# A change to a kernel

A Trainium2 kernel in Tile for eight cores. Each change is traced through the code before it is run; then its result is given, and at the end why.

## The inputs

From the reference program:

~~~python
D_MODEL = 1024
BATCH = 1
SEQ = 512
DEPTH = 1
CHUNK = 64
Q_BLOCK = 128
PLE_DIM = 256
EPS = 1e-6
NEG_INF = -1e30
MLA_HEADS = 8
MLA_Q_RANK = 256
MLA_KV_RANK = 128
MLA_NOPE = 64
MLA_ROPE = 32
MLA_QK = MLA_NOPE + MLA_ROPE
MLA_V = 64
ROPE_THETA = 10000.0
DIFF_HEADS = 4
DIFF_QK = 64
DIFF_V = 2 * DIFF_QK
MIX_WIDTH = MLA_HEADS * MLA_V + DIFF_HEADS * DIFF_V
NUM_BUCKETS = 32
MAX_DISTANCE = 1024
D_FF = 2816
CONV_WIDTH = 3
OFF_Q_LAT = 0
OFF_KV_LAT = OFF_Q_LAT + MLA_Q_RANK
OFF_K_ROPE = OFF_KV_LAT + MLA_KV_RANK
OFF_DIFF_Q = OFF_K_ROPE + MLA_ROPE
OFF_DIFF_K = OFF_DIFF_Q + DIFF_HEADS * 2 * DIFF_QK
OFF_DIFF_V = OFF_DIFF_K + DIFF_HEADS * 2 * DIFF_QK
IN_COLS = OFF_DIFF_V + DIFF_HEADS * DIFF_V
kernel_name = 'hybrid_mla_diffattn_convffn_ple'
~~~

The reference program's inputs, by name, type and shape, before any split over the cores:

~~~text
x: bfloat16 [1, 512, 1024]
p: bfloat16 [1, 1, 512, 256]
attn_norm_g: bfloat16 [1, 1024]
w_in: bfloat16 [1, 1024, 1952]
q_lat_norm_g: bfloat16 [1, 256]
w_uq: bfloat16 [1, 256, 768]
kv_lat_norm_g: bfloat16 [1, 128]
w_ukv: bfloat16 [1, 128, 1024]
mla_q_norm_g: bfloat16 [1, 96]
mla_k_norm_g: bfloat16 [1, 96]
diff_q_norm_g: bfloat16 [1, 64]
diff_k_norm_g: bfloat16 [1, 64]
lambda_q1: bfloat16 [1, 64]
lambda_k1: bfloat16 [1, 64]
lambda_q2: bfloat16 [1, 64]
lambda_k2: bfloat16 [1, 64]
diff_out_norm_g: bfloat16 [1, 128]
rel_bias: bfloat16 [32, 4]
w_out: bfloat16 [1, 1024, 1024]
ffn_norm_g: bfloat16 [1, 1024]
w_gate: bfloat16 [1, 1024, 2816]
w_up: bfloat16 [1, 1024, 2816]
conv_w: bfloat16 [1, 3, 2816]
conv_b: bfloat16 [1, 2816]
w_down: bfloat16 [1, 2816, 1024]
ple_norm_g: bfloat16 [1, 1024]
w_ple_gate: bfloat16 [1, 1024, 1024]
w_ple_proj: bfloat16 [1, 256, 1024]
~~~

## The kernel

This version passes the check below.

~~~python
import math
import numpy as np
import concourse.bass as bass
from concourse import mybir
from concourse.libnrt import PhysicalAddress
from concourse.replica_groups import get_dma_mask_from_physical, logical_to_physical_core_id
G8 = [list(range(8))]
BF = mybir.dt.bfloat16
F32 = mybir.dt.float32
F16 = mybir.dt.float16
A = mybir.ActivationFunctionType
O = mybir.AluOpType
X = mybir.AxisListType.X
AX = ("core_a", "core_b", "hbm")
PAIR = ("core_a", "core_b")
EPS = 1e-6
SY = mybir.DependencyInfo(mybir.DependencyClass.Sync, mybir.DependencyReason.DATA)
NS = mybir.DependencyInfo(mybir.DependencyClass.NoSync, mybir.DependencyReason.DATA)
NEG = -1e30
LAM_INIT = 0.2
BW = 736
XS = 1.0 / 16
def input_shard_spec():
    return {
        "p": (None, None, AX, None),
        "w_uq": (None, None, PAIR),
        "w_ukv": (None, None, PAIR),
        "rel_bias": (None, PAIR),
        "w_gate": (None, None, AX),
        "w_up": (None, None, AX),
        "conv_w": (None, None, AX),
        "conv_b": (None, AX),
        "w_down": (None, AX, None),
    }
def _bucket(rel):
    nb, me = 16, 8
    n = np.abs(rel)
    nf = np.maximum(n, 1).astype(np.float32)
    large = me + (np.log(nf / np.float32(me)) / np.float32(math.log(1024 / me)) * np.float32(nb - me)).astype(np.int32)
    large = np.minimum(large, nb - 1)
    return (rel > 0).astype(np.int32) * nb + np.where(n < me, n, large)
def _consts():
    ident = np.eye(128, dtype=np.float32)
    anti = ident[::-1].copy()
    i = np.arange(128)
    pair = (i[:, None] % 64 == i[None, :] % 64).astype(np.float32)
    blk = (i[:, None] // 64 == i[None, :] // 64).astype(np.float32)
    mask = np.zeros((128, 256), np.float32)
    for pp in range(128):
        mask[pp, (4 - pp // 32) * 64:] = NEG
    inv = np.float32(10000.0) ** (-np.arange(16, dtype=np.float32) / np.float32(16))
    def cs(pos):
        ang = pos.astype(np.float32)[..., None] * inv
        c, s = np.cos(ang), np.sin(ang)
        return np.concatenate([c, c, -s, s], axis=-1).astype(np.float32)
    kt = cs(np.arange(512).reshape(4, 128).T).reshape(128, 256)
    qt = []
    for par in range(2):
        qpos = np.stack([256 * u + 64 * (i // 32) + 32 * par + i % 32 for u in range(2)], axis=1)
        qt.append(cs(qpos).reshape(128, 128))
    oh = np.zeros((2, 32, BW), np.float32)
    for par in range(2):
        rel = np.arange(BW) - 479 - 32 * par
        ok = np.abs(rel) <= 511
        oh[par, _bucket(np.clip(rel, -511, 511)), np.arange(BW)] = ok
    bf = np.concatenate([anti, blk, mask], axis=1)
    return ident, bf, pair, kt, np.stack(qt), oh
def kernel(tc, ins, outs):
    import contextlib
    import ml_dtypes
    nc = tc.nc
    v, s, g, pe, sp = nc.vector, nc.scalar, nc.gpsimd, nc.tensor, nc.sync
    c_id, c_bf, c_pair, c_kt, c_qt, c_oh = _consts()
    bf16 = ml_dtypes.bfloat16
    c_id = nc.inline_tensor(c_id.astype(bf16), name="c_id")
    c_bf = nc.inline_tensor(c_bf.astype(bf16), name="c_bf")
    c_pair = nc.inline_tensor(c_pair, name="c_pair")
    c_kt = nc.inline_tensor(c_kt, name="c_kt")
    c_qt = nc.inline_tensor(c_qt, name="c_qt")
    c_oh = nc.inline_tensor(c_oh.astype(bf16), name="c_oh")
    s.preload_act_table_set("natural_log_exp_and_others")
    with contextlib.ExitStack() as st:
        W = st.enter_context(tc.sbuf_pool(name="w", bufs=1))
        R2 = st.enter_context(tc.sbuf_pool(name="rot", bufs=3))
        PS = st.enter_context(tc.psum_pool(name="ps", bufs=1))
        def nosync(a, b):
            tc.add_manual_dep(a.ins, b.ins.name, NS, reason="order")
        def T(name, shape, dt=BF, tag=None):
            return W.tile(shape, dt, name=name, tag=tag or name)
        def bank(name, slot, dt=F32):
            return PS.tile([128, 512 if dt == F32 else 1024], dt, name=name, tag="bank%d" % slot)
        def warm(n, slot, after=None, N=512):
            w = bank("warm", slot)
            with tc.high_priority(offset=-3000):
                for _ in range(n):
                    m_ = pe.matmul(w[:, 0:N], lhsT=wz[:, 0:128], rhs=wz[:, 0:N], start=True, stop=True)
                    if after is not None:
                        nosync(m_, after)
        x2d = ins["x"][0]
        w_in = ins["w_in"][0].rearrange("(k p) c -> p k c", p=128)
        identt = T("ident", [128, 128])
        sp.dma_start(out=identt[:], in_=c_id[:])
        ident = identt[:]
        x_sb = [T("x_sb%d" % t, [128, 1024], tag="A%d" % t) for t in range(4)]
        for t in range(2):
            sp.dma_start(out=x_sb[t][:], in_=x2d[128 * t:128 * t + 128, :])
        vp1 = T("vp1", [8, 128])
        s.dma_start(out=vp1[:], in_=ins["attn_norm_g"][0].rearrange("(k p) -> k p", p=128))
        pid = sp.partition_id()
        par = sp.snap(pid & 1)
        hj = sp.snap((pid >> 1) & 3)
        for t in range(2, 4):
            sp.dma_start(out=x_sb[t][:], in_=x2d[128 * t:128 * t + 128, :])
        def rows(name, n):
            return ins[name][0].rearrange("(k p) -> k p", p=128) if n > 1 else ins[name][0].unsqueeze(0)
        vp2 = T("vp2", [6, 128])
        g.dma_start(out=vp2[0:2, :], in_=rows("q_lat_norm_g", 2))
        g.dma_start(out=vp2[2:3, :], in_=rows("kv_lat_norm_g", 1))
        rb = T("rb", [32, 1])
        g.dma_start(out=rb[:], in_=ins["rel_bias"][:, :])
        g.dma_start(out=vp2[3:4, :], in_=rows("diff_out_norm_g", 1))
        g.dma_start(out=vp2[4:5, :].rearrange("p (h d) -> p h d", h=2), in_=ins["diff_q_norm_g"][0:1, :].unsqueeze(1).to_broadcast([1, 2, 64]))
        g.dma_start(out=vp2[5:6, :].rearrange("p (h d) -> p h d", h=2), in_=ins["diff_k_norm_g"][0:1, :].unsqueeze(1).to_broadcast([1, 2, 64]))
        ohs = T("ohs", [32, BW])
        sp.dma_start(out=ohs[:], in_=c_oh[bass.ds(par, 1)].rearrange("a b c -> (a b) c"))
        w_lat = [T("w_lat%d" % h, [128, 4, 416]) for h in range(2)]
        wv = T("wv", [128, 8, 128])
        wk = T("wk", [128, 8, 128])
        wq = T("wq", [128, 8, 128])
        for h in range(2):
            sp.dma_start(out=w_lat[h][:], in_=w_in[:, 4 * h:4 * h + 4, 0:416])
        w_ukv = T("w_ukv", [128, 256])
        w_uq = T("w_uq", [128, 2, 192])
        sp.dma_start(out=w_ukv[:], in_=ins["w_ukv"][0])
        sp.dma_start(out=w_uq[:], in_=ins["w_uq"][0].rearrange("(k p) c -> p k c", p=128))
        ktab = T("ktab", [128, 256], F32)
        sp.dma_start(out=ktab[:], in_=c_kt[:])
        qtab = T("qtab", [128, 128], F32)
        sp.dma_start(out=qtab[:], in_=c_qt[bass.ds(par, 1)].rearrange("a p c -> (a p) c"))
        sp.dma_start(out=wk[:], in_=w_in[:, :, bass.ds(hj * 128 + 928, 128)])
        gq = T("gq", [128, 96])
        gk = T("gk", [128, 96])
        g.dma_start(out=gk[:], in_=ins["mla_k_norm_g"][0].partition_broadcast(128))
        g.dma_start(out=gq[:], in_=ins["mla_q_norm_g"][0].partition_broadcast(128))
        wz = T("wz", [128, 512])
        v.memset(wz[:], 0.0)
        epsb = T("epsb", [128, 1], F32)
        v.memset(epsb[:], EPS)
        epsx = T("epsx", [128, 1], F32)
        v.memset(epsx[:], EPS * XS * XS)
        scb = T("scb", [128, 2], F32)
        v.memset(scb[:, 0:1], -0.5 * math.log(96.0))
        v.memset(scb[:, 1:2], -0.5 * math.log(64.0))
        ones = T("ones", [128, 2])
        v.memset(ones[:, 0:1], 1.0)
        v.memset(ones[:, 1:2], 0.5)
        onef = T("onef", [1, 1], F32)
        v.memset(onef[:], 1.0)
        fin = [T("fin%d" % c, [128, 4, 512]) for c in range(2)]
        for f_ in fin:
            v.memset(f_[:], 0.0)
        qdz = [T("qdz%d" % m, [128, 256]) for m in range(2)]
        for q_ in qdz:
            g.memset(q_[:], 0.0)
        gpar = g.partition_id()
        parg = g.snap(gpar & 1)
        mhalf = T("mhalf", [128, 1], F32)
        g.memset(mhalf[:], -0.5)
        gqr = T("gqr", [1, 96], F32)
        g.memset(gqr[:], 1.0)
        ssx = T("ssx", [128, 4], F32)
        ax = T("ax", [128, 4], F32)
        xT = [T("xT%d" % u, [128, 8, 256], F16) for u in range(2)]
        xq = [T("xq%d" % u, [128, 8, 128], F16) for u in range(2)]
        ET = mybir.EngineType
        region = tc.manual_schedule(engines={ET.PE, ET.DVE, ET.Activation, ET.Pool})
        region.__enter__()
        junk = [T("junk%d" % e, [128, 1024]) for e in range(2)]
        xd, xa = [None] * 4, [None] * 4
        ND = 5
        def sumsq(t):
            s.activation(junk[0][:], x_sb[t][:], A.Square, accum_out=ssx[:, t:t + 1])
        def sumsq_d(t):
            v.scalar_tensor_tensor(junk[1][:], x_sb[t][:], 1.0, x_sb[t][:], O.mult, O.mult, accum_out=ssx[:, t:t + 1])
        def tr(t):
            xd[t] = bank("xd", t, BF)
            xa[t] = bank("xa", 4 + t % 2, BF)
            for k in range(8):
                o, c = (xd[t], k) if k < ND else (xa[t], k - ND)
                pe.transpose(o[:, 128 * c:128 * c + 128], x_sb[t][:, 128 * k:128 * k + 128], ident)
        def dummy(n, N=512):
            for _ in range(n):
                pe.matmul(wbank[:, 0:N], lhsT=wz[:, 0:128], rhs=wz[:, 0:N], start=True, stop=True)
        def evac_d(t):
            v.tensor_tensor(xT[t // 2][:, 0:ND, 128 * (t % 2):128 * (t % 2) + 128], xd[t][:, 0:128 * ND].rearrange("p (k r) -> p k r", r=128), vc1[:, 0:ND].unsqueeze(2).to_broadcast([128, ND, 128]), O.mult)
        def evac_a(t):
            for k in range(ND, 8):
                s.activation(xT[t // 2][:, k, 128 * (t % 2):128 * (t % 2) + 128], xa[t][:, 128 * (k - ND):128 * (k - ND) + 128], A.Copy, scale=vc1[:, k:k + 1])
        def halves(a, n):
            return a.rearrange("p k (c i) -> p k c i", i=n)
        def pick(u):
            for t in range(2):
                g.tensor_copy(
                    halves(xq[u][:, :, 64 * t:64 * t + 64], 32),
                    halves(xT[u][:, :, 128 * t:128 * t + 128], 64)[:, :, :, bass.ds(parg * 32, 32)],
                )
        selb = T("selb", [128, 64])
        g.tensor_copy(selb[:].rearrange("p (c i) -> p c i", i=32), ident.rearrange("p (c i) -> p c i", i=64)[:, :, bass.ds(parg * 32, 32)])
        self_ = T("self", [128, 64], F32)
        g.tensor_copy(self_[:], selb[:])
        identf = T("identf", [128, 128], F32)
        g.tensor_copy(identf[:], ident)
        wbank = bank("warm", 7)
        dummy(5)
        vp1p = bank("vc1p", 6, BF)
        pe.transpose(vp1p[:, 0:8], vp1[:], ident[0:8, 0:8])
        vc1 = T("vc1", [128, 8], F32)
        v.tensor_scalar(vc1[:], vp1p[:, 0:8], XS, None, O.mult)
        id16t = T("id16", [128, 128], F16)
        id16 = id16t[:]
        dummy(1)
        tr(0)
        sumsq(0)
        evac_d(0)
        dummy(1)
        tr(1)
        evac_a(0)
        evac_d(1)
        dummy(1)
        tr(2)
        evac_a(1)
        evac_d(2)
        pick(0)
        dummy(1, 256)
        tr(3)
        evac_a(2)
        evac_d(3)
        evac_a(3)
        pick(1)
        brow = T("brow", [1, BW])
        for h in range(2):
            bps = bank("bps", (0, 7)[h])
            pe.matmul(bps[0:1, 0:BW // 2], lhsT=rb[:], rhs=ohs[:, h * BW // 2:(h + 1) * BW // 2], start=True, stop=True)
            s.activation(brow[:, h * BW // 2:(h + 1) * BW // 2], bps[0:1, 0:BW // 2], A.Copy)
        v.tensor_copy(id16t[:], ident)
        sumsq_d(2)
        sumsq(1)
        sumsq_d(3)
        lnx = T("lnx", [128, 4], F32)
        se128 = T("se128", [128, 4], F32)
        g.tensor_scalar(se128[:], ssx[:], 128 * EPS * XS * XS / 1024, 128 * EPS * EPS * XS * XS, O.mult, O.add)
        se64 = T("se64", [128, 4])
        g.tensor_scalar(se64[:], ssx[:], 64 * EPS * XS * XS / 1024, 64 * EPS * EPS * XS * XS, O.mult, O.add)
        bd = nc.dram_tensor("bias_scratch", [1, BW], BF)
        sp.dma_start(out=bd[:, :], in_=brow[:])
        sp.dma_start(out=wq[:], in_=w_in[:, :, bass.ds(hj * 128 + 416, 128)])
        sp.dma_start(out=wv[:], in_=w_in[:, :, bass.ds(hj * 128 + 1440, 128)])
        cb = T("cb", [128, 512])
        sp.dma_start(out=cb[:], in_=c_bf[:])
        anti, blk, maskr = cb[:, 0:128], cb[:, 128:256], cb[:, 256:512]
        bias = T("bias", [128, 768])
        for u in range(2):
            K = 256 + 256 * u
            for c in range(4):
                sp.dma_start(out=bias[32 * c:32 * c + 32, 256 * u:256 * u + K], in_=bass.AP(bd, 256 * (1 - u) + 64 * c, [[1, 32], [1, K]]))
        vp3 = T("vp3", [16, 128])
        sp.dma_start(out=vp3[0:8, :], in_=rows("ffn_norm_g", 8))
        sp.dma_start(out=vp3[8:16, :], in_=rows("ple_norm_g", 8))
        cw = T("cw", [4, 352])
        sp.dma_start(out=cw[0:3, :], in_=ins["conv_w"][0])
        sp.dma_start(out=cw[3:4, :], in_=ins["conv_b"][0:1, :])
        lv = T("lv", [128, 4, 64])
        for i, nm_ in enumerate(("lambda_q1", "lambda_k1", "lambda_q2", "lambda_k2")):
            sp.dma_start(out=lv[:, i, :], in_=ins[nm_][0].partition_broadcast(128))
        w_g = T("w_g", [128, 8, 352])
        w_u = T("w_u", [128, 8, 352])
        for wt, nm_ in ((w_g, "w_gate"), (w_u, "w_up")):
            for h in range(2):
                sp.dma_start(out=wt[:, 4 * h:4 * h + 4, :], in_=ins[nm_][0].rearrange("(k p) c -> p k c", p=128)[:, 4 * h:4 * h + 4, :])
        p_sb = T("p_sb", [64, 256])
        sp.dma_start(out=p_sb[:], in_=ins["p"][0, 0])
        w_out = [T("w_out%d" % h, [128, 4, 1024]) for h in range(2)]
        wo = ins["w_out"][0].rearrange("(k p) c -> p k c", p=128)
        for kt in range(8):
            sp.dma_start(out=w_out[kt // 4][:, kt % 4, :], in_=wo[:, kt, :])
        xr = T("xr", [128, 512])
        for n in range(2):
            sp.dma_start(out=xr[64 * n:64 * n + 64, :], in_=x2d[bass.ds(pid * 64, 64), 512 * n:512 * n + 512])
        pairM = T("pairM", [128, 128], F32)
        sp.dma_start(out=pairM[:], in_=c_pair[:])
        kAB = T("kAB", [128, 4, 2, 32], F32)
        qAB = T("qAB", [128, 2, 2, 32], F32)
        def rope_table(tab, src, gg, n):
            sv = src[:].rearrange("p (t a h i) -> p t a h i", a=2, h=2, i=16)
            g.tensor_tensor(tab[:, :, 0, :], src[:].rearrange("p (t a i) -> p t a i", a=2, i=32)[:, :, 0, :], gg[:, 64:96].unsqueeze(1).to_broadcast([128, n, 32]), O.mult)
            for h in range(2):
                g.tensor_tensor(tab[:, :, 1, 16 * h:16 * h + 16], sv[:, :, 1, h, :], gg[:, 80 - 16 * h:96 - 16 * h].unsqueeze(1).to_broadcast([128, n, 16]), O.mult)
        g.tensor_tensor(gqr[:, 0:64], gq[0:1, 0:64], gk[0:1, 0:64], O.mult)
        rope_table(kAB, ktab, gk, 4)
        zk = [bank("zk%d" % u, 1 + u) for u in range(2)]
        for h in range(2):
            if h == 1:
                vc2p = bank("vc2p", 6, BF)
                pe.transpose(vc2p[:, 0:6], vp2[:], ident[0:6, 0:6])
            for u in range(2):
                for k in range(4):
                    pe.matmul(zk[u][:, 0:256], lhsT=w_lat[h][:, k, 256:384], rhs=xT[u][:, 4 * h + k, :], start=(h == 0 and k == 0), stop=(h == 1 and k == 3))
        vc2 = T("vc2", [128, 6], F32)
        v.tensor_copy(vc2[:], vc2p[:, 0:6])
        rps = bank("rps", 3)
        for t in range(4):
            for k in range(8):
                pe.matmul(rps[:, 32 * t:32 * t + 32], lhsT=xT[t // 2][:, k, 128 * (t % 2):128 * (t % 2) + 128], rhs=w_lat[k // 4][:, k % 4, 384:416], start=(k == 0), stop=(k == 7))
        zq = bank("zq", 5)
        def zq_mm(u):
            for i in range(2):
                for k in range(8):
                    pe.matmul(zq[:, 256 * i + 128 * u:256 * i + 128 * u + 128], lhsT=w_lat[k // 4][:, k % 4, 128 * i:128 * i + 128], rhs=xq[u][:, k, :], start=(k == 0), stop=(k == 7))
        gdqk = T("gdqk", [128, 1], F32)
        g.tensor_tensor(gdqk[:], vc2[:, 4:5], vc2[:, 5:6], O.mult)
        god = T("god", [128, 1], F32)
        g.tensor_scalar(god[:], vc2[:, 3:4], 1.0 - LAM_INIT, 1.0, O.mult, O.mult)
        zkT = T("zkT", [128, 512], F16)
        sqk = T("sqk", [128, 512])
        for u in range(2):
            v.tensor_scalar(zkT[:, 256 * u:256 * u + 256], zk[u][:, 0:256], vc2[:, 2:3], None, O.mult)
            s.activation(sqk[:, 256 - 256 * u:512 - 256 * u], zk[1 - u][:, 0:256], A.Square)
        s.activation(lnx[:], ssx[:], A.Ln, bias=epsx[:], scale=XS * XS / 1024)
        s.activation(ax[:], lnx[:], A.Exp, scale=-0.5)
        zq_mm(0)
        mps = [bank("mps0", 4), bank("mps1", 6)]
        mkv = [d[:].rearrange("p (t m c) -> p t m c", m=2, c=128) for d in mps]
        for t in range(4):
            pe.matmul(mps[t // 2][:, 256 * (t % 2):256 * (t % 2) + 256], lhsT=zkT[:, 128 * t:128 * t + 128], rhs=w_ukv[:], start=True, stop=True)
        ssp = bank("ssp", 0)
        pe.matmul(ssp[:, 0:4], lhsT=identf[:], rhs=se128[:], start=True, stop=False)
        for t in range(4):
            pe.matmul(ssp[:, t:t + 1], lhsT=sqk[:, 128 * t:128 * t + 128], rhs=ones[:, 0:1], start=False, stop=(t == 3))
        gqp = bank("gqp", 7)
        pe.matmul(gqp[0:96, 0:1], lhsT=gqr[:], rhs=onef[:], start=True, stop=True)
        msq = T("msq", [128, 8, 64], F32)
        for h in range(2):
            s.activation(msq[:, 4 * h:4 * h + 4, :], mkv[h][:, :, :, 0:64].rearrange("p t m c -> p (t m) c"), A.Square)
        krs = T("krs", [128, 4, 32], F32)
        v.tensor_tensor(krs[:], rps[:, 0:128].rearrange("p (t c) -> p t c", c=32), ax[:].unsqueeze(2).to_broadcast([128, 4, 32]), O.mult)
        krq = T("krq", [128, 4, 32], F32)
        krA = T("krA", [128, 4, 32], F32)
        krB = T("krB", [128, 4, 32], F32)
        g.tensor_tensor(krA[:], krs[:], kAB[:, :, 0, :], O.mult)
        for h in range(2):
            g.tensor_tensor(krB[:, :, 16 * h:16 * h + 16], krs[:, :, 16 - 16 * h:32 - 16 * h], kAB[:, :, 1, 16 * h:16 * h + 16], O.mult)
        g.tensor_tensor(krA[:], krA[:], krB[:], O.add)
        rope_table(qAB, qtab, gq, 2)
        lnl = T("lnl", [128, 6], F32)
        sl_ = T("sl", [128, 6], F32)
        sl2 = T("sl2", [128, 6], F32)
        s.activation(lnl[:, 0:4], ssp[:, 0:4], A.Ln, scale=1.0 / 128)
        s.activation(sl2[:, 0:4], lnl[:, 0:4], A.Exp, scale=-1.0)
        s.activation(sl_[:, 0:4], lnl[:, 0:4], A.Exp, scale=-0.5)
        zq_mm(1)
        mss = T("mss", [128, 12], F32)
        mssv = mss[:].rearrange("p (t m) -> p t m", m=2)
        mln = T("mln", [128, 12], F32)
        mrs = T("mrs", [128, 12], F32)
        mrv = mrs[:].rearrange("p (t m) -> p t m", m=2)
        mrl = T("mrl", [128, 6, 2], F32)
        mrlf = mrl[:].rearrange("p t m -> p (t m)")
        krss = T("krss", [128, 4], F32)
        gqk = T("gqk", [96, 1], F32)
        v.tensor_tensor(krq[:], krs[:], krs[:], O.mult)
        v.tensor_reduce(krss[:], krq[:], X, O.add)
        v.tensor_copy(gqk[:], gqp[0:96, 0:1])
        v.tensor_reduce(mss[:, 0:8], msq[:], X, O.add)
        v.tensor_tensor(mssv[:, 0:4], mssv[:, 0:4], sl2[:, 0:4].unsqueeze(2).to_broadcast([128, 4, 2]), O.mult)
        v.tensor_tensor(mssv[:, 0:4], mssv[:, 0:4], krss[:].unsqueeze(2).to_broadcast([128, 4, 2]), O.add)
        s.activation(mln[:, 0:8], mss[:, 0:8], A.Ln, bias=epsb[:], scale=1.0 / 96)
        s.activation(mrs[:, 0:8], mln[:, 0:8], A.Exp, scale=-0.5)
        zqT = T("zqT", [128, 512], F16)
        for i in range(2):
            v.tensor_scalar(zqT[:, 256 * i:256 * i + 256], zq[:, 256 * i:256 * i + 256], vc2[:, i:i + 1], None, O.mult)
        sqq = T("sqq", [128, 512])
        s.activation(sqq[:], zq[:], A.Square)
        kd = bank("kd", 1)
        for u in range(2):
            for k in range(8):
                pe.matmul(kd[:, 256 * u:256 * u + 256], lhsT=wk[:, k, :], rhs=xT[u][:, k, :], start=(k == 0), stop=(k == 7))
            if u == 0:
                mq = bank("mq", 7)
                for u_ in range(2):
                    for i in range(2):
                        pe.matmul(mq[:, 192 * u_:192 * u_ + 192], lhsT=zqT[:, 256 * i + 128 * u_:256 * i + 128 * u_ + 128], rhs=w_uq[:, i, :], start=(i == 0), stop=(i == 1))
        qraw = mq[:, 0:384].rearrange("p (t d) -> p t d", d=96)
        qmn = T("qmn", [128, 4, 96], F16)
        qrr = T("qrr", [128, 2, 2, 32], F32)
        qA = T("qA", [128, 2, 2, 32], F32)
        qB = T("qB", [128, 2, 2, 32], F32)
        mqsq = T("mqsq", [128, 384], F32)
        kmn = T("kmn", [128, 4, 2, 96], F16)
        vm = T("vm", [128, 4, 2, 64])
        v.tensor_tensor(mrl[:, 0:4], mrv[:, 0:4], sl_[:, 0:4].unsqueeze(2).to_broadcast([128, 4, 2]), O.mult)
        g.tensor_tensor(kmn[:, :, :, 64:96], krA[:].unsqueeze(2).to_broadcast([128, 4, 2, 32]), mrv[:, 0:4].unsqueeze(3).to_broadcast([128, 4, 2, 32]), O.mult)
        for h in range(2):
            v.tensor_tensor(kmn[:, 2 * h:2 * h + 2, :, 0:64], mkv[h][:, :, :, 0:64], mrl[:, 2 * h:2 * h + 2, :].unsqueeze(3).to_broadcast([128, 2, 2, 64]), O.mult)
        v.tensor_copy(qrr[:].rearrange("p u m d -> p (u m) d"), qraw[:, :, 64:96])
        s.activation(qmn[:, :, 0:64], qraw[:, :, 0:64], A.Copy)
        s.activation(mqsq[:], mq[:, 0:384], A.Square)
        g.tensor_tensor(qA[:], qrr[:], qAB[:, :, 0, :].unsqueeze(2).to_broadcast([128, 2, 2, 32]), O.mult)
        for h in range(2):
            g.tensor_tensor(qB[:, :, :, 16 * h:16 * h + 16], qrr[:, :, :, 16 - 16 * h:32 - 16 * h], qAB[:, :, 1, 16 * h:16 * h + 16].unsqueeze(2).to_broadcast([128, 2, 2, 16]), O.mult)
        g.tensor_tensor(qmn[:, :, 64:96], qA[:].rearrange("p u m d -> p (u m) d"), qB[:].rearrange("p u m d -> p (u m) d"), O.add)
        ssq = bank("ssq", 3)
        for t in range(2):
            pe.matmul(ssq[64 * t:64 * t + 64, 0:2], lhsT=self_[:], rhs=se128[:].rearrange("p (u t) -> p t u", t=2)[:, t], start=True, stop=False)
        for u in range(2):
            for i in range(2):
                pe.matmul(ssq[:, u:u + 1], lhsT=sqq[:, 256 * i + 128 * u:256 * i + 128 * u + 128], rhs=ones[:, 1:2], start=False, stop=(u == 1 and i == 1))
        dsk = T("dsk", [128, 512])
        s.activation(dsk[:], kd[:], A.Square)
        s.activation(lnl[:, 4:6], ssq[:, 0:2], A.Ln, scale=1.0 / 128)
        s.activation(sl2[:, 4:6], lnl[:, 4:6], A.Exp, scale=-1.0)
        s.activation(sl_[:, 4:6], lnl[:, 4:6], A.Exp, scale=-0.5)
        v.tensor_reduce(mss[:, 8:12], mqsq[:].rearrange("p (t d) -> p t d", d=96), X, O.add)
        v.tensor_tensor(mssv[:, 4:6], mssv[:, 4:6], sl2[:, 4:6].unsqueeze(2).to_broadcast([128, 2, 2]), O.mult)
        rdk = T("rdk", [128, 512], F32)
        kdT = T("kdT", [128, 512])
        rdq = T("rdq", [128, 256], F32)
        vd = T("vd", [128, 4, 128])
        s.activation(mln[:, 8:12], mss[:, 8:12], A.Ln, bias=epsb[:], scale=1.0 / 96)
        s.activation(mrs[:, 8:12], mln[:, 8:12], A.Exp, scale=-0.5, bias=scb[:, 0:1])
        g.tensor_tensor(mrl[:, 4:6], mrv[:, 4:6], sl_[:, 4:6].unsqueeze(2).to_broadcast([128, 2, 2]), O.mult)
        lp = T("lp", [128, 2, 64], F32)
        lvv = lv[:].rearrange("p (a b) d -> p a b d", b=2)
        qd = bank("qd", 2)
        def qd_mm(u):
            for k in range(8):
                pe.matmul(qd[:, 128 * u:128 * u + 128], lhsT=wq[:, k, :], rhs=xq[u][:, k, :], start=(k == 0), stop=(k == 7))
        kmT = T("kmT", [96, 2, 512], F16)
        ktp = bank("ktp", 0, F16)
        for t in range(4):
            for m in range(2):
                pe.transpose(ktp[0:96, 512 * m + 128 * t:512 * m + 128 * t + 128], kmn[:, t, m, :], id16)
        v.tensor_copy(kmT[:], ktp[0:96, :].rearrange("p (m c) -> p m c", m=2))
        dkp = bank("dkp", 3)
        pe.matmul(dkp[:], lhsT=blk, rhs=dsk[:], start=True, stop=False)
        for t in range(4):
            pe.matmul(dkp[:, 128 * t:128 * t + 128], lhsT=se64[:, t:t + 1].to_broadcast([128, 128]), rhs=ident, start=False, stop=(t == 3))
        qd_mm(0)
        qtp = bank("qtp", 5, F16)
        for i in range(4):
            pe.transpose(qtp[0:96, 128 * i:128 * i + 128], qmn[:, i, :], id16)
        qmT = T("qmT", [96, 4, 128], F16)
        v.tensor_scalar(qmT[:].rearrange("p m c -> p (m c)"), qtp[0:96, 0:512], gqk[:], None, O.mult)
        qd_mm(1)
        s.activation(rdk[:], dkp[:], A.Ln, scale=1.0 / 64)
        s.activation(rdk[:], rdk[:], A.Exp, scale=-0.5)
        dsq = T("dsq", [128, 256])
        s.activation(dsq[:], qd[:, 0:256], A.Square)
        for h in range(2):
            v.tensor_tensor(vm[:, 2 * h:2 * h + 2], mkv[h][:, :, :, 64:128], sl_[:, 2 * h:2 * h + 2].unsqueeze(2).unsqueeze(3).to_broadcast([128, 2, 2, 64]), O.mult)
        for u in range(2):
            lo = 512 * u
            g.tensor_tensor(bias[:, lo:lo + 256], bias[:, lo:lo + 256], maskr, O.add)
        vc3p = bank("vc3p", 4, BF)
        vc3 = T("vc3", [128, 16], F32)
        cwc = T("cwc", [128, 12], F32)
        def late_vecs():
            pe.transpose(vc3p[:, 0:16], vp3[:], ident[0:16, 0:16])
            for m in range(3):
                M = 96 if m == 2 else 128
                pe.transpose(vc3p[0:M, 16 + 4 * m:20 + 4 * m], cw[:, 128 * m:128 * m + M], ident[0:4, 0:4])
            s.activation(vc3[:], vc3p[:, 0:16], A.Copy)
            s.activation(cwc[:, 0:8], vc3p[:, 16:24], A.Copy)
            s.activation(cwc[0:96, 8:12], vc3p[0:96, 24:28], A.Copy)
        sm = T("sm", [128, 8], F32)
        nm = T("nm", [128, 8], F32)
        rc = T("rc", [128, 8], F32)
        steps = [(1, 1, (0,)), (0, 1, (0,)), (0, 1, (1,)), (0, 0, (0,)), (0, 0, (1,)), (1, 1, (1,)), (1, 0, (0, 1))]
        SB, PB, TP, TB = [None] * 7, [None] * 7, [None] * 7, [None] * 7
        def col(f, u, m):
            return 4 * f + 2 * u + m
        def stS(i):
            f, u, ms = steps[i]
            K = 256 + 256 * u
            sps = SB[i] = bank("sps", (5, 0, 3, 7, 5, 0, 3)[i])
            for e, m in enumerate(ms):
                o = sps[:, K * e:K * e + K]
                if f == 0:
                    pe.matmul(o, lhsT=qdz[m][:, 128 * u:128 * u + 128], rhs=kdT[:, 0:K], start=True, stop=False)
                    pe.matmul(o, lhsT=anti, rhs=bias[:, 256 * u:256 * u + K], start=False, stop=True)
                else:
                    pe.matmul(o, lhsT=qmT[:, 2 * u + m, :], rhs=kmT[:, m, 0:K], start=True, stop=False)
                    pe.matmul(o[:, K - 256:K], lhsT=anti, rhs=maskr, start=False, stop=True)
        def stM(i, split=False):
            f, u, ms = steps[i]
            K = 256 + 256 * u
            c = col(f, u, ms[0])
            n = len(ms)
            v.tensor_reduce(nm[:, c:c + n], SB[i][:, 0:K * n].rearrange("p (e k) -> p e k", e=n), X, O.max, negate=True)
            q = 8 + 2 * u + ms[0]
            def unit():
                v.tensor_tensor(nm[:, c:c + n], nm[:, c:c + n], mrlf[:, q:q + n], O.mult)
            if split:
                return unit
            if f == 1:
                unit()
        def stE(i):
            f, u, ms = steps[i]
            K = 256 + 256 * u
            P = PB[i] = R2.tile([128, 512], F16, name="P", tag="P", bufs=7)
            for e, m in enumerate(ms):
                c = col(f, u, m)
                s.activation(P[:, K * e:K * e + K], SB[i][:, K * e:K * e + K], A.Exp, bias=nm[:, c:c + 1], scale=(mrlf[:, 8 + 2 * u + m:9 + 2 * u + m] if f == 1 else 1.0), accum_out=sm[:, c:c + 1])
        def width(i):
            f, u, ms = steps[i]
            return (256 + 256 * u) * len(ms)
        nt = [0]
        def fill(n=1):
            for _ in range(n):
                pe.matmul(oM[:, 256:512], lhsT=wz[:, 0:128], rhs=wz[:, 0:256], start=True, stop=True)
        def stT(i):
            TP[i] = bank("tp", (1, 2, 1, 7, 5)[nt[0]], BF if steps[i][0] == 0 else F16)
            nt[0] += 1
            for b in range(width(i) // 128):
                pe.transpose(TP[i][:, 128 * b:128 * b + 128], PB[i][:, 128 * b:128 * b + 128], ident if steps[i][0] == 0 else id16)
        def stC(i, eng=0):
            TB[i] = R2.tile([128, 512], BF if steps[i][0] == 0 else F16, name="PT", tag="PT", bufs=4)
            w = width(i)
            if eng == 0:
                v.tensor_copy(TB[i][:, 0:w], TP[i][:, 0:w])
            else:
                s.activation(TB[i][:, 0:w], TP[i][:, 0:w], A.Copy)
        rcn = T("rcn", [128, 2], F32)
        odn = T("odn", [128, 2, 128])
        ods = T("ods", [128, 128], F32)
        oss = T("oss", [128, 2], F32)
        esm = T("esm", [128, 2], F32)
        def rcp(u):
            v.reciprocal(rc[:, 2 * u:2 * u + 2], sm[:, 2 * u:2 * u + 2])
        def rcm(u):
            v.scalar_tensor_tensor(rcn[:, u:u + 1], rc[:, 2 * u + 1:2 * u + 2], nlam[:], sm[:, 2 * u:2 * u + 1], O.mult, O.mult)
            v.scalar_tensor_tensor(esm[:, u:u + 1], sm[:, 2 * u:2 * u + 1], EPS, sm[:, 2 * u:2 * u + 1], O.mult, O.mult)
        def rms(u):
            s.activation(ods[:], oD[:, 128 * u:128 * u + 128], A.Square, accum_out=oss[:, u:u + 1])
            s.activation(oss[:, u:u + 1], oss[:, u:u + 1], A.Ln, bias=esm[:, u:u + 1], scale=1.0 / 128)
            s.activation(oss[:, u:u + 1], oss[:, u:u + 1], A.Exp, scale=-0.5)
        def stX(i):
            u = steps[i][1]
            w = width(i)
            Pc = R2.tile([128, 512], BF, name="Pc", tag="Pc", bufs=2)
            v.scalar_tensor_tensor(Pc[:, 0:w], PB[i][:, 0:w], rcn[:, u:u + 1], PB[i - 1][:, 0:w], O.mult, O.add)
            PB[i] = Pc
        def stO(i):
            f, u, ms = steps[i]
            nb = 2 + 2 * u
            if f == 0:
                for b in range(nb):
                    pe.matmul(oD[:, 128 * u:128 * u + 128], lhsT=TB[i][:, 128 * b:128 * b + 128], rhs=vd[:, b, :], start=(b == 0), stop=(b == nb - 1))
                return
            for e, m in enumerate(ms):
                for b in range(nb):
                    lh = TB[i][:, 128 * (nb * e + b):128 * (nb * e + b) + 128]
                    pe.matmul(oM[:, 128 * u + 64 * m:128 * u + 64 * m + 64], lhsT=lh, rhs=vm[:, b, m, :], start=(b == 0), stop=(b == nb - 1))
        vps = bank("vps", 6)
        def v_mm(t):
            for k in range(8):
                pe.matmul(vps[:, 128 * t:128 * t + 128], lhsT=xT[t // 2][:, k, 128 * (t % 2):128 * (t % 2) + 128], rhs=wv[:, k, :], start=(k == 0), stop=(k == 7))
        stS(0)
        dqp = bank("dqp", 7)
        pe.matmul(dqp[:, 0:256], lhsT=blk, rhs=dsq[:], start=True, stop=False)
        for u in range(2):
            for t in range(2):
                c = 128 * u + 64 * t
                pe.matmul(dqp[:, c:c + 64], lhsT=se64[:, 2 * u + t:2 * u + t + 1].to_broadcast([128, 128]), rhs=selb[:], start=False, stop=(u == 1 and t == 1))
        g.tensor_tensor(lp[:], lvv[:, :, 0, :], lvv[:, :, 1, :], O.mult)
        s.activation(rdq[:], dqp[:, 0:256], A.Ln, scale=1.0 / 64)
        s.activation(rdq[:], rdq[:], A.Exp, scale=-0.5, bias=scb[:, 1:2])
        v_mm(0)
        late_vecs()
        for wt in (w_g, w_u):
            for k in range(8):
                g.tensor_scalar(wt[:, k, :], wt[:, k, :], vc3[:, k:k + 1], 1.0, O.mult, O.mult)
        oM = bank("oM", 4)
        v_mm(1)
        v_mm(2)
        v.tensor_tensor(kdT[:], kd[:], rdk[:], O.mult)
        stM(0)
        stE(0)
        for m in range(2):
            h = slice(64 * m, 64 * m + 64)
            v.scalar_tensor_tensor(qdz[m][h, :], qd[h, 0:256], gdqk[h], rdq[h], O.mult, O.mult)
        ls = T("ls", [128, 2], F32)
        nlam = T("nlam", [128, 1], F32)
        v.tensor_reduce(ls[:], lp[:], X, O.add)
        s.activation(ls[:], ls[:], A.Exp)
        stS(1)
        stS(2)
        def vd_c(t):
            s.activation(vd[:, t, :], vps[:, 128 * t:128 * t + 128], A.Copy, scale=ax[:, t:t + 1])
        for t in range(3):
            vd_c(t)
        stM(1)
        stE(1)
        stT(0)
        v_mm(3)
        stM(2)
        stE(2)
        vd_c(3)
        stC(0)
        stS(3)
        stM(3)
        stE(3)
        stS(4)
        stO(0)
        v.tensor_tensor(nlam[:], ls[:, 1:2], ls[:, 0:1], O.subtract)
        v.tensor_scalar(nlam[:], nlam[:], -LAM_INIT, None, O.add)
        stM(4)
        stE(4)
        stS(5)
        M5 = stM(5, True)
        rcp(1)
        M5()
        stE(5)
        stS(6)
        rcm(1)
        M6 = stM(6, True)
        rcp(0)
        M6()
        stE(6)
        rcm(0)
        oD = bank("oD", 6)
        stX(2)
        fill(8)
        stT(5)
        stC(5)
        stT(2)
        stC(2, 1)
        stX(4)
        stT(6)
        stC(6)
        stT(4)
        stO(5)
        stO(2)
        stC(4)
        yds = T("yds", [128, 256])
        yms = T("yms", [128, 256])
        omn = T("omn", [128, 256])
        otp = bank("otp", 3, BF)
        omp = bank("omp", 7, BF)
        v.reciprocal(rc[:, 4:8], sm[:, 4:8])
        rms(1)
        stO(6)
        v.tensor_tensor(omn[:].rearrange("p (c d) -> p c d", d=64), oM[:, 0:256].rearrange("p (c d) -> p c d", d=64), rc[:, 4:8].unsqueeze(2).to_broadcast([128, 4, 64]), O.mult)
        stO(4)
        rms(0)
        for u in range(2):
            pe.transpose(omp[:, 128 * u:128 * u + 128], omn[:, 128 * u:128 * u + 128], ident)
        wbank = bank("warm", 1)
        dummy(3)
        v.tensor_copy(yms[:], omp[:, 0:256])
        for u in (1, 0):
            v.tensor_scalar(odn[:, u, :], oD[:, 128 * u:128 * u + 128], oss[:, u:u + 1], None, O.mult)
            pe.transpose(otp[:, 128 * u:128 * u + 128], odn[:, u, :], ident)
        pps = bank("pps", 0, BF)
        for k in range(2):
            pe.transpose(pps[:, 64 * k:64 * k + 64], p_sb[:, 128 * k:128 * k + 128], ident[0:64, 0:64])
        v.tensor_scalar(yds[:], otp[:, 0:256], god[:], None, O.mult)
        dummy(1)
        pT = T("pT", [128, 2, 64])
        s.activation(pT[:].rearrange("p k r -> p (k r)"), pps[:, 0:128], A.Copy, scale=0.5)
        region.__exit__(None, None, None)
        y2 = T("y2", [128, 2, 8, 32])
        yd, ym = y2[:, 0], y2[:, 1]
        with tc.collective(replica_groups=G8, shared_outs=[y2[:]], sems=2) as cc:
            inc = [cc.remote_dma_broadcast_einops(dst, src[:].rearrange("p (q i) -> p q i", i=32), remote_sem=cc.sems[c], rearrange="R p S f -> S p R f") for c, (dst, src) in enumerate(((ym, yms), (yd, yds)))]
            for c in range(2):
                cc.wait_inc(cc.sems[c], inc[c], acquire=[(ym, yd)[c]])
        region = tc.manual_schedule(engines={ET.PE, ET.DVE, ET.Activation})
        region.__enter__()
        FP = ((0, 1), (1, 2), (2, 4))
        x1p = [bank("x1p%d" % c, (2, 7, 6)[c]) for c in range(3)]
        def x1_mm(part, c, js):
            lo, hi = FP[c]
            for j in js:
                for n in range(2):
                    pe.matmul(x1p[c][64 * n:64 * n + 64, 0:128 * (hi - lo)], lhsT=(ym, yd)[part].rearrange("p r c -> p (r c)")[:, 64 * j:64 * j + 64], rhs=w_out[part][:, j, 512 * n + 128 * lo:512 * n + 128 * hi], start=(part == 0 and j == 0), stop=(part == 1 and j == 3))
        for c in range(3):
            x1_mm(0, c, range(4))
        x1b = [T("x1b%d" % c, [128, 128 * (hi - lo)]) for c, (lo, hi) in enumerate(FP)]
        h1T = [T("h1T%d" % c, [128, hi - lo, 128]) for c, (lo, hi) in enumerate(FP)]
        h1p = [bank("h1p%d" % c, (4, 5, 3)[c], BF) for c in range(3)]
        ss1 = T("ss1", [128, 3], F32)
        sqj = T("sqj", [128, 512], BF)
        def x1_b(c):
            lo, hi = FP[c]
            v.tensor_tensor(x1b[c][:], x1p[c][:, 0:128 * (hi - lo)], xr[:, 128 * lo:128 * hi], O.add)
        def x1_t(c):
            lo, hi = FP[c]
            for k in range(hi - lo):
                pe.transpose(h1p[c][:, 128 * k:128 * k + 128], x1b[c][:, 128 * k:128 * k + 128], ident)
            if c < 2:
                s.activation(h1T[c][:].rearrange("p k r -> p (k r)"), h1p[c][:, 0:128 * (hi - lo)], A.Copy)
            else:
                v.tensor_copy(h1T[c][:].rearrange("p k r -> p (k r)"), h1p[c][:, 0:128 * (hi - lo)])
        x1_mm(1, 0, range(4))
        x1_b(0)
        x1_mm(1, 1, range(4))
        x1_b(1)
        x1_mm(1, 2, range(2))
        x1_t(0)
        x1_mm(1, 2, range(2, 4))
        x1_b(2)
        x1_t(1)
        x1_t(2)
        for c, (lo, hi) in enumerate(FP):
            s.activation(sqj[:, 128 * lo:128 * hi], x1b[c][:], A.Square, accum_out=ss1[:, c:c + 1])
        ss1t = T("ss1t", [128, 1], F32)
        v.tensor_reduce(ss1t[:], ss1[:], X, O.add)
        pss = bank("pss", 0)
        pe.matmul(pss[:, 0:64], lhsT=ss1t[:].to_broadcast([128, 128]), rhs=pairM[:, 0:64], start=True, stop=True)
        wbank = bank("warm", 1)
        dummy(2)
        x1 = T("x1", [128, 512], F32)
        for c, (lo, hi) in enumerate(FP):
            v.tensor_tensor(x1[:, 128 * lo:128 * hi], x1p[c][:, 0:128 * (hi - lo)], xr[:, 128 * lo:128 * hi], O.add)
        r1s = T("r1s", [128, 64], F32)
        s.activation(r1s[:], pss[:, 0:64], A.Ln, bias=epsb[:], scale=1.0 / 1024)
        s.activation(r1s[:], r1s[:], A.Exp, scale=-0.5)
        s.preload_act_table_set("silu_and_others")
        hT = [T("hT%d" % c, [128, 8, hi - lo, 2, 64]) for c, (lo, hi) in enumerate(FP)]
        r1b = T("r1b", [128, 8, 64], F32)
        with tc.collective(replica_groups=G8, shared_outs=[h[:] for h in hT] + [r1b[:]], sems=4) as cc:
            inc = [
                cc.remote_dma_broadcast_einops(hT[c][:].rearrange("p r k n i -> p r (k n i)"), h1T[c][:].rearrange("p k r -> p (k r)"), remote_sem=cc.sems[c], repeat="R p f -> S p R f")
                for c in range(3)
            ]
            inc.append(cc.remote_dma_broadcast_einops(r1b[:], r1s[:], remote_sem=cc.sems[3], repeat="R p f -> S p R f"))
            for c in range(4):
                cc.wait_inc(cc.sems[c], inc[c], acquire=[(hT + [r1b])[c][:]])
        r1bc = r1b[:].rearrange("p r i -> p (r i)")
        Ms = [128, 128, 96]
        kb = [(c, k, n) for c, (lo, hi) in enumerate(FP) for k in range(lo, hi) for n in range(2)]
        def ffn_mm(ps, w, m, c, k, n):
            return pe.matmul(ps[0:Ms[m], :], lhsT=w[:, 4 * n + k, 128 * m:128 * m + Ms[m]], rhs=hT[c][:, :, k - FP[c][0], n, :], start=(c, k, n) == kb[0], stop=(c, k, n) == kb[-1])
        gps = [bank("gps%d" % m, (6, 7, 0)[m]) for m in range(3)]
        g0 = None
        for c in range(3):
            for m in range(3):
                for e in kb:
                    if e[0] == c:
                        gm = ffn_mm(gps[m], w_g, m, *e)
                        g0 = g0 or gm
        w_pg = T("w_pg", [128, 8, 1024])
        w_d = T("w_d", [128, 3, 1024])
        for m in range(3):
            d_ = sp.dma_start(out=w_d[0:Ms[m], m, :], in_=ins["w_down"][0, 128 * m:128 * m + Ms[m]])
            tc.add_manual_dep(d_.ins, g0.ins.name, SY, reason="after the broadcast")
        w_pp = T("w_pp", [128, 2, 1024])
        d_ = sp.dma_start(out=w_pp[:], in_=ins["w_ple_proj"][0].rearrange("(k p) c -> p k c", p=128))
        tc.add_manual_dep(d_.ins, g0.ins.name, SY, reason="after the broadcast")
        for h in range(4):
            d_ = sp.dma_start(out=w_pg[:, 2 * h:2 * h + 2, :], in_=ins["w_ple_gate"][0].rearrange("(k p) c -> p k c", p=128)[:, 2 * h:2 * h + 2, :])
            tc.add_manual_dep(d_.ins, g0.ins.name, SY, reason="after the broadcast")
        ups = [bank("ups%d" % m, 1 + m) for m in range(3)]
        for m in range(3):
            for e in kb:
                ffn_mm(ups[m], w_u, m, *e)
        act = [T("act%d" % m, [128, 512]) for m in range(3)]
        gn = [T("gn%d" % m, [128, 512], F32, tag="A%d" % m) for m in range(3)]
        cv = [R2.tile([128, 512], F32, name="cv", tag="cv", bufs=3) for m in range(3)]
        def f_gn(m):
            v.tensor_tensor(gn[m][0:Ms[m], :], gps[m][0:Ms[m], :], r1bc[0:Ms[m], :], O.mult)
        def f_id(m):
            s.activation(cv[m][0:Ms[m], :], gn[m][0:Ms[m], :], A.Identity, scale=cwc[0:Ms[m], 4 * m + 2:4 * m + 3], bias=cwc[0:Ms[m], 4 * m + 3:4 * m + 4])
        def f_tap(m):
            for j in (1, 2):
                v.scalar_tensor_tensor(cv[m][0:Ms[m], j:512], gn[m][0:Ms[m], 0:512 - j], cwc[0:Ms[m], 4 * m + 2 - j:4 * m + 3 - j], cv[m][0:Ms[m], j:512], O.mult, O.add)
        def f_silu(m):
            s.activation(cv[m][0:Ms[m], :], cv[m][0:Ms[m], :], A.Silu)
        def f_r1(e, m):
            e.tensor_tensor(cv[m][0:Ms[m], :], cv[m][0:Ms[m], :], r1bc[0:Ms[m], :], O.mult)
        def f_act(m):
            v.tensor_tensor(act[m][0:Ms[m], :], cv[m][0:Ms[m], :], ups[m][0:Ms[m], :], O.mult)
        f_gn(0)
        f_id(0)
        f_gn(1)
        f_id(1)
        f_tap(0)
        f_silu(0)
        f_gn(2)
        f_id(2)
        f_tap(1)
        f_silu(1)
        f_r1(g, 0)
        f_tap(2)
        f_silu(2)
        f_r1(g, 1)
        f_act(0)
        f_act(1)
        f_r1(v, 2)
        f_act(2)
        NP = 4
        ds = [T("ds%d" % c, [128, 8, 128]) for c in range(NP)]
        dr = [T("dr%d" % c, [128, 8, 128]) for c in range(NP)]
        dps = []
        def down_mm(dp, c, S0, ms):
            for m in ms:
                for e in range(4):
                    for n in range(2):
                        pe.matmul(dp[64 * n:64 * n + 64, 128 * e:128 * e + 128], lhsT=act[m][0:Ms[m], 64 * (S0 + e):64 * (S0 + e) + 64], rhs=w_d[0:Ms[m], m, 512 * n + 128 * c:512 * n + 128 * c + 128], start=(m == 0 and e == 0), stop=(m == 2 and e == 3))
        def down(c, part=(0, 4)):
            tiles = []
            for S0 in part:
                dp = bank("dp", (4, 5, 6)[len(dps) % 3])
                dps.append(dp)
                tiles.append((dp, S0))
            if c == 0:
                for dp, S0 in tiles:
                    down_mm(dp, c, S0, (0, 1))
            for dp, S0 in tiles:
                down_mm(dp, c, S0, (2,) if c == 0 else (0, 1, 2))
                o = ds[c][:, S0:S0 + 4, :].rearrange("p s f -> p (s f)")
                if c == 0 and S0 == 0:
                    v.tensor_copy(o, dp[:])
                else:
                    s.activation(o, dp[:], A.Copy)
        xs = [T("xs%d" % c, [128, 128], F32) for c in range(NP)]
        x2 = T("x2", [128, 512], F32, tag="rdk")
        x2b = [T("x2b%d" % c, [128, 128]) for c in range(NP)]
        h2T = T("h2T", [128, 4, 2, 64])
        ss2 = T("ss2", [128, NP], F32)
        ssm = T("ssm", [128, 2], F32)
        def ple_sum(c):
            cs = slice(128 * c, 128 * c + 128)
            if c < 1:
                v.tensor_reduce(xs[c][:], dr[c][:].rearrange("p r f -> p f r"), X, O.add)
                a = xs[c][:]
            else:
                x2p = bank("x2p", (1, 4, 5)[c % 3])
                for r in range(8):
                    pe.matmul(x2p[:, 0:128], lhsT=ident, rhs=dr[c][:, r, :], start=(r == 0), stop=(r == 7))
                a = x2p[:, 0:128]
            v.tensor_tensor(x2b[c][:], a, x1[:, cs], O.add)
            s.activation(sqj[:, cs], x2b[c][:], A.Square, scale=1.0 / 16, accum_out=(ss2[:, c:c + 1] if c < NP - 1 else ssm[:, 1:2]))
            return a
        h2ps = [None] * NP
        def ple_t(c):
            h2ps[c] = bank("h2p", (2, 6, 2, 6)[c], BF)
            pe.transpose(h2ps[c][:, 0:128], x2b[c][:], ident)
            for n in range(2):
                v.tensor_scalar(h2T[:, c, n, :], h2ps[c][:, 64 * n:64 * n + 64], vc3[:, 8 + 4 * n + c:9 + 4 * n + c], None, O.mult)
        def ple_g(c, ns=(0, 1)):
            for n_ in ns:
                for n in range(2):
                    pe.matmul(gp[64 * n:64 * n + 64, :], lhsT=h2T[:, c, n_, :], rhs=w_pg[:, 4 * n_ + c, 512 * n:512 * n + 512], start=(c == 0 and n_ == 0), stop=(c == NP - 1 and n_ == 1))
        def ple_x2(c, a):
            cs = slice(128 * c, 128 * c + 128)
            (v if c >= 1 else g).tensor_tensor(x2[:, cs], a, x1[:, cs], O.add)
        down(0)
        down(1)
        down(2)
        down(3, (0,))
        xa_ = [None] * NP
        gp = bank("gp", 0)
        ps2 = bank("ps2", 7)
        r2 = T("r2", [128, 1], F32)
        down(3, (4,))
        with tc.collective(replica_groups=G8, shared_outs=[d[:] for d in dr], sems=NP) as cc:
            inc = [cc.remote_dma_broadcast_einops(dr[c][:], ds[c][:], remote_sem=cc.sems[c], rearrange="R p S f -> S p R f") for c in range(NP)]
            for c in range(NP):
                cc.wait_inc(cc.sems[c], inc[c], acquire=[dr[c][:]])
        xa_[0] = ple_sum(0)
        ple_t(0)
        ple_x2(0, xa_[0])
        xa_[1] = ple_sum(1)
        ple_g(0)
        ple_t(1)
        g.tensor_tensor(ssm[:, 0:1], ss2[:, 0:1], ss2[:, 1:2], O.add)
        xa_[2] = ple_sum(2)
        ple_g(1)
        ple_t(2)
        g.tensor_tensor(ssm[:, 0:1], ssm[:, 0:1], ss2[:, 2:3], O.add)
        xa_[3] = ple_sum(3)
        ppj = bank("ppj", 3)
        for k in range(2):
            for n in range(2):
                pe.matmul(ppj[64 * n:64 * n + 64, :], lhsT=pT[:, k, :], rhs=w_pp[:, k, 512 * n:512 * n + 512], start=(k == 0), stop=(k == 1))
        ple_t(3)
        ple_g(2, (0,))
        pe.matmul(ps2[:, 0:2], lhsT=pairM[:], rhs=ssm[:], start=True, stop=True)
        v.tensor_scalar(r2[:], ps2[:, 0:1], ps2[:, 1:2], 4.0 * EPS, O.add, O.add)
        g.tensor_tensor(r2[:], r2[:], mhalf[:], O.pow)
        ple_g(2, (1,))
        ple_g(3)
        for c in range(1, NP):
            ple_x2(c, xa_[c])
        gt = T("gt", [128, 512], F32, tag="kmT")
        ob = T("ob", [128, 512])
        for c in range(2):
            cs = slice(256 * c, 256 * c + 256)
            s.activation(gt[:, cs], gp[:, cs], A.Tanh, scale=r2[:])
        for c in range(2):
            cs = slice(256 * c, 256 * c + 256)
            v.scalar_tensor_tensor(gt[:, cs], gt[:, cs], 1.0, ppj[:, cs], O.add, O.mult)
        for c in range(2):
            cs = slice(256 * c, 256 * c + 256)
            v.tensor_tensor(ob[:, cs], gt[:, cs], x2[:, cs], O.add)
        region.__exit__(None, None, None)
        ov = outs[0][0].rearrange("(h r p) (n f) -> h n p r f", p=64, n=2, h=2)
        for n in range(2):
            (sp, s)[n].dma_start(out=ov[0, n, :, 0], in_=ob[64 * n:64 * n + 64, :])
        with tc.collective(replica_groups=G8, shared_outs=[fin[0][:], fin[1][:]], sems=2) as cc:
            for arm in tc.SwitchCoreId([ET.Pool], n=128):
                me = arm.logical % 8
                base = arm.logical - me
                root = logical_to_physical_core_id(base, arm.node_id_4)
                to = PhysicalAddress.from_phys(root, node_id=arm.node_id_4)
                masks = [get_dma_mask_from_physical(logical_to_physical_core_id(base + r, arm.node_id_4), root) for r in range(8)]
                if me > 0:
                    cc.remote_dma(fin[me // 4][:, me % 4], ob[:], remote_sem=cc.sems[me // 4], pid=to.pnc, routing_id=to.rid, dma_engine_mask=masks[me])
                else:
                    cc.wait_entry_barrier(synchronizes=[fin[0][:], fin[1][:]])
                    for h in range(2):
                        cc.wait_inc(cc.sems[h], sum(bin(m).count("1") for m in masks[max(1, 4 * h):4 * h + 4]), acquire=[fin[h][:]])
        for h in range(2):
            for n in range(2):
                (sp, s)[n].dma_start(out=ov[h, n, :, 1 - h:], in_=fin[h][64 * n:64 * n + 64, 1 - h:])
~~~

## The check

Each version is built for the chip and then run in the instruction-level simulator with its race detector on. The run must end, and the outputs must be finite and agree with the reference within bounds. A version can fail by a data race, a semaphore race, a deadlock, NaN or inf, wrong values, a read of memory that it has not written, or a refusal by the build. The simulator fills memory that was never written with NaN and refuses most reads of bytes that still belong to an earlier tile. Tile gives a tile its slot at its first write; tiles of one tag take their slots in the order in which the code first writes them, while other ready work may be reordered; a deadlock over slots is found when the kernel is built. The race detector takes semaphore waits and drains, with what follows from them, as order. Queue order serves between TensorE's matmuls and transposes, except in the row-tile case below; on another engine it does not order a compute instruction's write after an earlier compute instruction's read, whatever the distance. It also counts as data races, when nothing orders them, two engines on one PSUM bank and 32-partition quadrant, reads included; two matmuls from different row tiles of one tiling mode into one bank and quadrant; and two Pool instructions in which different Q7 cores both read or both write the same 16 partitions, the cores being counted from each operand's start partition. A wait on an engine's compute instruction covers its earlier compute instructions. Most reads of SBUF or PSUM bytes last written under another tensor's name are refused, padding included.

## Change 1, to the kernel above

~~~diff
--- before.py
+++ after.py
@@ -156,9 +156,7 @@
         v.memset(ones[:, 1:2], 0.5)
         onef = T("onef", [1, 1], F32)
         v.memset(onef[:], 1.0)
-        fin = [T("fin%d" % c, [128, 4, 512]) for c in range(2)]
-        for f_ in fin:
-            v.memset(f_[:], 0.0)
+        fin = nc.dram_tensor("fin", [512, 1024], BF)
         qdz = [T("qdz%d" % m, [128, 256]) for m in range(2)]
         for q_ in qdz:
             g.memset(q_[:], 0.0)
@@ -760,6 +758,9 @@
         for h in range(4):
             d_ = sp.dma_start(out=w_pg[:, 2 * h:2 * h + 2, :], in_=ins["w_ple_gate"][0].rearrange("(k p) c -> p k c", p=128)[:, 2 * h:2 * h + 2, :])
             tc.add_manual_dep(d_.ins, g0.ins.name, SY, reason="after the broadcast")
+        for h in range(7):
+            d_ = sp.dma_start(out=fin[64 * h + 64:64 * h + 128, :].rearrange("p (n f) -> (p n) f", n=2), in_=wz[:])
+            tc.add_manual_dep(d_.ins, g0.ins.name, SY, reason="after the broadcast")
         ups = [bank("ups%d" % m, 1 + m) for m in range(3)]
         for m in range(3):
             for e in kb:
@@ -908,7 +909,7 @@
         ov = outs[0][0].rearrange("(h r p) (n f) -> h n p r f", p=64, n=2, h=2)
         for n in range(2):
             (sp, s)[n].dma_start(out=ov[0, n, :, 0], in_=ob[64 * n:64 * n + 64, :])
-        with tc.collective(replica_groups=G8, shared_outs=[fin[0][:], fin[1][:]], sems=2) as cc:
+        with tc.collective(replica_groups=G8, shared_outs=[fin[:, :]], sems=2) as cc:
             for arm in tc.SwitchCoreId([ET.Pool], n=128):
                 me = arm.logical % 8
                 base = arm.logical - me
@@ -916,11 +917,13 @@
                 to = PhysicalAddress.from_phys(root, node_id=arm.node_id_4)
                 masks = [get_dma_mask_from_physical(logical_to_physical_core_id(base + r, arm.node_id_4), root) for r in range(8)]
                 if me > 0:
-                    cc.remote_dma(fin[me // 4][:, me % 4], ob[:], remote_sem=cc.sems[me // 4], pid=to.pnc, routing_id=to.rid, dma_engine_mask=masks[me])
+                    cc.remote_dma(fin[64 * me:64 * me + 64, :].rearrange("p (n f) -> n p f", n=2), ob[:], remote_sem=cc.sems[me // 4], pid=to.pnc, routing_id=to.rid, dma_engine_mask=masks[me])
                 else:
-                    cc.wait_entry_barrier(synchronizes=[fin[0][:], fin[1][:]])
+                    cc.wait_entry_barrier(synchronizes=[fin[:, :]])
                     for h in range(2):
-                        cc.wait_inc(cc.sems[h], sum(bin(m).count("1") for m in masks[max(1, 4 * h):4 * h + 4]), acquire=[fin[h][:]])
-        for h in range(2):
-            for n in range(2):
-                (sp, s)[n].dma_start(out=ov[h, n, :, 1 - h:], in_=fin[h][64 * n:64 * n + 64, 1 - h:])
+                        cc.wait_inc(cc.sems[h], sum(bin(m).count("1") for m in masks[max(1, 4 * h):4 * h + 4]), acquire=[fin[256 * h:256 * h + 256, :]])
+        o2 = outs[0][0]
+        sp.dma_start(out=o2[64:160, :], in_=fin[64:160, :])
+        s.dma_start(out=o2[160:256, :], in_=fin[160:256, :])
+        sp.dma_start(out=o2[256:384, :], in_=fin[256:384, :])
+        s.dma_start(out=o2[384:512, :], in_=fin[384:512, :])
~~~

### Trace

1. The hunks in order.
 - Hunk 1 replaces two SBUF tiles `fin0` and `fin1` (each [128, 4, 512] bf16, 4096 bytes per partition) and their Vector memsets with one DRAM tensor `fin` [512, 1024] bf16.
 - Hunk 2 adds seven SP DMAs from `wz` into rows 64 to 511 of `fin`, each made dependent on `g0`.
 - Hunk 3 names `fin[:, :]` as the shared output of the last collective.
 - Hunk 4 sends into a DRAM slice, changes the barrier and acquire operands, and replaces four final DMAs with four row-range copies.

2. Zero-fill shapes. `fin[64 * h + 64:64 * h + 128, :].rearrange("p (n f) -> (p n) f", n=2)` is 64 rows of 1024 read as 128 rows of 512. A row of 1024 splits into two adjacent runs of 512, so the merged step is 512 throughout. The source `wz[:]` is [128, 512] bf16, so shapes and dtypes agree. Trip h=0 covers rows 64 to 127, h=3 covers 256 to 319, and h=6 covers 448 to 511. The end is 512, within the tensor. The ranges are disjoint.

3. Is `wz` still its own bytes at that time? `wz = T("wz", [128, 512])` has its own tag in a pool with `bufs=1`, and no other `T` call uses that tag. It is written once by `v.memset(wz[:], 0.0)`; the later warm-up matmuls only read it. The DMA reads initialized zeros, and no later write creates a hazard.

4. Are rows 0 to 63 of `fin` ever read? The final copies read 64:160, 160:256, 256:384 and 384:512. Row 64 is the first. The fill covers 64 to 511, so a core that receives nothing still reads zeros. Output rows 0 to 63 come from `ov[0, n, :, 0]`: in `(h r p)` with h=2 and p=64, r is 4, and h=0, r=0 is rows 0 to 63. Together these five pieces cover 0 to 511 exactly once, with no two writes overlapping.

5. Placement of the fill. The additions are issued on SP after the `w_pg` loads, inside the region that is manual for PE, DVE and Activation, not SP. `tc.add_manual_dep(d_.ins, g0.ins.name, SY, ...)` has the same direction as the neighbouring weight loads: the DMA after the matmul. `g0` does not depend on `fin`, so no wait circle appears. `ups` and the later work up to the last collective do not read `fin`.

6. Can a remote write meet the zero fill on core 0? `shared_outs=[fin[:, :]]` and `cc.wait_entry_barrier(synchronizes=[fin[:, :]])` name the full tensor, so both fill and barrier concern the same object. The old version relied on the same pair of statements for the memsets. Tile must order a DRAM write before a later access for this: `bias_scratch` is likewise an `nc.dram_tensor`, written from `brow` and read back into `bias`, so tracking through DRAM already carries a real dependency here. The fill must therefore finish before readiness is announced; a late zero over received data does not follow from the lines.

7. Values of the remote write. The source `ob` has partition 64n+p holding row p, columns 512n onward. The destination `fin[64 * me:64 * me + 64, :].rearrange("p (n f) -> n p f", n=2)` has dims [2, 64, 512], iterated n, then p, then f. Source order is partition 64n+p, then f. Element (n=1, p=3, f=5) is source partition 67, column 5, and goes to row 64·me+3, column 517. That is correct. For me=1 the rows are 64 to 127; me=4 gives 256 to 319; me=7 gives 448 to 511.

8. Is that operand pair legal? The destination has three dims and the source two, with 65536 elements each. On the SBUF side dim 0 alone gives partitions, as the Trainium skill's SBUF page requires; leaving `ob` flat respects this. The destination is DRAM, where no partition rule applies. Whether `remote_dma` insists on equal ranks is not printed. The Trainium skill's hang page speaks of a remote DMA into HBM, so such a destination exists. How a peer's address of an internal DRAM tensor is formed is also not printed.

9. Semaphore counts. Senders 1 to 3 use `cc.sems[0]`, 4 to 7 use `cc.sems[1]`. For h=0 the sum is over `masks[1:4]`; for h=1 over `masks[4:8]`. Each counts the mask bits of its senders. The destination's slowest dim is now 2 where it was 128. The Trainium skill's DMA page sizes the spray by both slowest dims, but says that SWDGE posts from all engines whatever the shape. That passage concerns ordinary DMAs, and the increment rule of `remote_dma` under a mask is not printed. The printed call passes an explicit mask, unchanged, so no mismatch is shown.

10. Final copies against arrivals. `acquire=[fin[256 * h:256 * h + 256, :]]` covers rows 0 to 255 for h=0 and 256 to 511 for h=1. Copies 64:160 and 160:256 lie in the first; 256:384 and 384:512 lie in the second. None crosses the boundary. On other cores the same reads depend on the fill. DRAM-to-DRAM shapes are [96, 1024], [96, 1024], [128, 1024], [128, 1024], equal on both sides, with no cast, so SP and Activation may issue them.

11. Removed code. The SBUF `fin` tiles had no other readers; the only remaining uses of the name are the DRAM tensor. Their memsets carried no wait that another instruction used. SBUF use falls by 8192 bytes per partition, so space cannot tighten.

12. Weighing. Coverage, values, initialization and acquire ranges all close. The riskiest new access is the remote write into `fin[64 * me:64 * me + 64, :]`: its order is closed by `shared_outs=[fin[:, :]]` and the acquired ranges of `cc.wait_inc`, while builder treatment of a 3-D DRAM destination stays unseen. A refusal by the build is the main remaining possibility, but no printed line demands it. The forecast is that the version passes.

Verdict before the run: it passes the check (chance of passing: 60 in 100).

### Result

The version passed the check.

## Why change 1 passed

A near version produced NaN or inf:

~~~text
concourse.bass_interp.WorkerFailure: Worker process crashed during simulation: 3 (exit code 1), 5 (exit code 1), 6 (exit code 1), 7 (exit code 1), 8 (exit code 1)
Worker 3 raised bass_rust.NonfiniteError: fin has 98304 nan elements, 100%
(The other workers' errors are in this exception's `raised`, and on stderr.)
~~~

From that version to this one:

~~~diff
--- before.py
+++ after.py
@@ -759,4 +759,7 @@
             d_ = sp.dma_start(out=w_pg[:, 2 * h:2 * h + 2, :], in_=ins["w_ple_gate"][0].rearrange("(k p) c -> p k c", p=128)[:, 2 * h:2 * h + 2, :])
             tc.add_manual_dep(d_.ins, g0.ins.name, SY, reason="after the broadcast")
+        for h in range(7):
+            d_ = sp.dma_start(out=fin[64 * h + 64:64 * h + 128, :].rearrange("p (n f) -> (p n) f", n=2), in_=wz[:])
+            tc.add_manual_dep(d_.ins, g0.ins.name, SY, reason="after the broadcast")
         ups = [bank("ups%d" % m, 1 + m) for m in range(3)]
         for m in range(3):
~~~

The easiest break is initialization. The change removes `v.memset(f_[:], 0.0)` and makes `fin` a DRAM tensor that, on seven of eight cores, receives nothing: only the arm with `me == 0` is a destination. Yet the four final copies run on every core and read rows 64 to 511.

The lines that keep it right are the seven DMAs from `wz` into `fin[64 * h + 64:64 * h + 128, :]`. They cover exactly 7 × 64 = 448 rows, 64 to 511, with zeros set by `v.memset(wz[:], 0.0)`. Row 0 to 63 is never read.

The near version differs only by lacking that loop. Its message, "fin has 98304 nan elements, 100%", fits a copy of 96 rows × 1024 = 98304 elements, so likely `fin[64:160, :]` or `fin[160:256, :]`; the message does not say which. The failing workers it lists, 3, 5, 6, 7 and 8, fit cores that receive nothing.

On core 0, `cc.wait_entry_barrier(synchronizes=[fin[:, :]])` names the filled tensor, and `acquire=[fin[256 * h:256 * h + 256, :]]` makes later reads of each half wait for its count. `cc.wait_inc` itself executes nothing; the acquired ranges do the ordering. The deciding rule, that the simulator fills memory that was never written with NaN, comes from the stated check and the message.

The trace in hindsight. Step 4 decided it: the fill covers rows 64 to 511, so a core that receives nothing still reads zeros. Steps 2 and 3 supplied the fill's ranges and source.



Step 6 rested partly on analogy with `bias_scratch` for dependency tracking through DRAM. Steps 8 and 9 left unseen the builder's handling of a three-dim DRAM destination and the increment rule under a mask. The pass settles these for the build and simulator: the destination was accepted, the counts were met and no race was reported. A chip run is not shown.

To carry over. When a receive buffer moves to DRAM and its memset is removed, check that every core, including those that receive nothing, has each row it later reads written first, under that tensor's name.
